# A change to a kernel

A Trainium2 kernel in raw Bass. Each change is traced through the code before it is run; then its result is given, and at the end why.

## The inputs

From the reference program:

~~~python
D_MODEL = 1024
BATCH = 1
SEQ = 512
DEPTH = 1
F32 = jnp.float32
CHUNK = 64
N_BRANCH = 4
BRANCH_WIDTH = D_MODEL
EPS = 1e-6
SSM_HEAD_DIM = 64
SSM_HEADS = BRANCH_WIDTH // SSM_HEAD_DIM
SSM_GROUPS = 4
SSM_STATE = 128
SSM_CONV = 4
SSM_XBC = BRANCH_WIDTH + 2 * SSM_GROUPS * SSM_STATE
LRU_BLOCKS = 16
LRU_BLOCK = BRANCH_WIDTH // LRU_BLOCKS
LRU_CONV = 4
LRU_C = 8.0
RET_HEADS = 8
RET_QK_DIM = 64
RET_V_DIM = BRANCH_WIDTH // RET_HEADS
RET_QK = RET_HEADS * RET_QK_DIM
ROPE_BASE = 10000.0
RWKV_HEAD = 64
RWKV_HEADS = BRANCH_WIDTH // RWKV_HEAD
RWKV_W_LORA = 64
RWKV_A_LORA = 64
RWKV_G_LORA = 128
RWKV_IN = 3 * BRANCH_WIDTH + RWKV_W_LORA + RWKV_A_LORA + RWKV_G_LORA
RWKV_LN_EPS = 64e-5
D_FF = 256 * ((8 * D_MODEL // 3 + 255) // 256)
FFN_CONV = 3
IN_SPLITS = (BRANCH_WIDTH, SSM_XBC, SSM_HEADS,
             BRANCH_WIDTH, BRANCH_WIDTH,
             RET_QK, RET_QK, BRANCH_WIDTH, BRANCH_WIDTH,
             RWKV_IN,
             N_BRANCH * D_MODEL)
def setup_inputs(seed=0):
    out = dict(first_inputs(seed))
    for name, value in second_inputs(seed + 1).items():
        if name != "x":
            out[name + "_2"] = value
    return out
def setup_inputs(seed=0):
    import zlib
    import numpy as np
    out = dict(_drawn_inputs(seed))
    spreads = {}
    factors = {'c_2': 8.0,
     'ctx_2': 8.0,
     'c_ctx_2': 8.0,
     'w_mod_2': 8.0,
     'b_mod_2': 8.0,
     'norm_mix_2': 8.0,
     'norm_ffn_2': 8.0,
     'w_in_2': 8.0,
     'conv_qkv_2': 8.0,
     'a_log_2': 8.0,
     'dt_bias_2': 8.0,
     'gdn_norm_2': 8.0,
     'na_rpb_2': 8.0,
     'w_out_2': 8.0,
     'w_router_2': 8.0,
     'w_gate_2': 8.0,
     'w_up_2': 8.0,
     'w_down_2': 8.0}
    for name, (base, spread) in spreads.items():
        noise = np.random.default_rng([zlib.crc32(name.encode()), seed]).standard_normal(out[name].shape)
        drawn = base * np.exp(spread * noise) if base else spread * noise
        out[name] = __import__('jax').numpy.asarray(drawn.astype(out[name].dtype))
    for name, factor in factors.items():
        out[name] = (out[name] * factor).astype(out[name].dtype)
    return out
~~~

## The kernel

This version passes the check below. Parts that the changes do not touch are left out, as marked.

~~~python
from contextlib import ExitStack
import numpy as np
import concourse.bass as bass
from concourse import mybir
F32 = mybir.dt.float32
ALU = mybir.AluOpType
ACT = mybir.ActivationFunctionType
AX = mybir.AxisListType
P = 128
D = 1024
KT = D // P
T = 512
TT = T // P
HT = T // 2
EPS = 1e-6
CHUNK = 64
FF = 2816
FT = FF // P
CTX = 256
PLANES = 90
H_PL = 0
MRG_PL = 8
RING_PL = 16
RING = 6
WORK = RING_PL + 2 * RING
# ... lines 26 to 113 left out
class Chain:
    def __init__(self, sem):
        self.sem, self.n = sem, 0
# ... lines 117 to 120 left out
class Core:
    def __init__(self, nc, ctx, dram):
        self.nc, self.ctx, self.dram = nc, ctx, dram
        self.phases = None
        self.arena = self.sb("arena", PLANES * T)
# ... lines 126 to 130 left out
        self.loaded = [self.sem(f"loaded{i}") for i in range(RING)]
        self.piece_done = self.sem("piece_done")
        self.pieces = 0
        self.ahead = 0
        self.plan, self.planned = [], 0
        self.act_evac = self.sem("act_evac")
        self.dve_evac = self.sem("dve_evac")
# ... lines 138 to 140 left out
        self.st_mul, self.st_cop, self.st_sumd, self.st_sump, self.st_asm, self.st_t = (
            self.sem(f"halves_{x}") for x in ("product", "copied", "sum_dve", "sum_pool", "assembled", "turned"))
        self.n_mul = self.n_cop = self.n_sumd = self.n_sump = self.n_asm = self.n_t = 0
        self.dve_chain = Chain(self.sem("dve_chain"))
        self.act_chain = Chain(self.sem("act_chain"))
        self.pool_chain = Chain(self.sem("pool_chain"))
        self.rms = [self.sem(f"rms_{s}") for s in ("squared", "summed", "inverse", "root", "ready")]
# ... lines 148 to 150 left out
    def sb(self, name, n):
        return self.ctx.enter_context(self.nc.sbuf_tensor(name, [P, n], F32))
    def sem(self, name):
        s = (self.phases or self.ctx).enter_context(self.nc.semaphore(name))
        if self.phases:
            self.used.append(s)
        return s
# ... lines 158 to 165 left out
    def pl(self, i, n=1):
        return self.arena[:, i * T:(i + n) * T]
    def col(self, name, i=0, n=1):
        a = COL_AT[name] + i
        return self.params[:, a:a + n]
    def const(self, name, n=None):
        a = CONST_AT[name]
        return self.cst[:, a:a + (n or dict(CONSTS)[name])]
    def bank(self, b):
        return self.ps[:, b, :]
def load_phase(k, moves, done=None):
    done = done or k.sem(f"moved{k.nc.next_id()}")
    with k.nc.Block() as block:
        @block.sync
        def _(sp):
            for dst, src in moves:
                sp.dma_start(dst, src).then_inc(done, 16)
            sp.wait_ge(done, 16 * len(moves))
def plan(k, step, *args, ring=False, **more):
# ... lines 185 to 197 stand in the diff
                    break
                if later is experts_phase:
                    following = [expert_source(k, *piece) for piece in expert_order()[:RING]]
                    break
            more = dict(more, following=following)
        step(*args, **more)
    k.plan.clear()
def load_following(k, sp, following):
    for i, src in enumerate(following):
        g = k.pieces_end + i
        if g >= RING:
            sp.wait_ge(k.piece_done, g - RING + 1)
        sp.dma_start(k.pl(RING_PL + 2 * (g % RING), 2)[:, :src.shape[-1]], src).then_inc(k.loaded[g % RING], 16)
class Fill:
    def __init__(self, k, fills, banks, tag):
        self.k, self.fills, self.banks = k, fills, banks
        self.piece0, self.ahead = k.pieces, k.ahead
        self.out = k.sem(f"{tag}_fill_out")
        self.step = 0
        k.pieces_end = k.pieces = self.piece0 + len(fills)
    def sync(self, sp, following):
        k = self.k
        for i, (src, _, _) in enumerate(self.fills):
# ... lines 221 to 223 left out
            if g >= RING:
                sp.wait_ge(k.piece_done, g - RING + 1)
            sp.dma_start(k.pl(RING_PL + 2 * (g % RING), 2), src).then_inc(k.loaded[g % RING], 16)
        load_following(k, sp, following)
    def products(self, pe, count):
        k = self.k
        for _ in range(min(count, KT * len(self.fills) - self.step)):
            i, q = divmod(self.step, KT)
            g = self.piece0 + i
            if q == 0:
                pe.wait_ge(k.loaded[g % RING], 16 * (g // RING + 1))
# ... lines 235 to 246 left out
def job(pieces, rhs, eng, dst, m=P, n=T, **more):
    return dict(pieces=pieces, rhs=rhs, eng=eng, dst=dst, m=m, n=n, **more)
def wtile(w, i, kt=KT):
    return [(w[i, :, a * P:min(a + 8, kt) * P], a, min(8, kt - a)) for a in range(0, kt, 8)]
def project_phase(k, jobs, following=(), beside=None, moves=(), ahead=None, side=None, halves=None, afterwards=None, tail=None):
# ... lines 252 to 254 left out
    piece0, a0, d0, c0, q0 = k.pieces, k.n_act, k.n_dve, k.n_conv, k.n_post
    last_piece, evac, na, nd, nconv, npost, np_ = [], [], 0, 0, 0, 0, 0
# ... lines 257 to 276 left out
    pieces = [p for j in jobs for p in j["pieces"]]
    k.pieces_end = piece0 + np_
# ... lines 279 to 284 left out
    def slot(g):
        return k.pl(RING_PL + 2 * (g % RING), 2)
    with nc.Block() as block:
# ... lines 288 to 384 left out
        def _(dve):
            link = lambda ins: k.dve_chain(dve, ins)
            def take(i, j):
                dve.wait_ge(k.piece_done, last_piece[i])
                src, dst, n = k.bank(i % BANKS)[0:j["m"], 0:j["n"]], j["dst"], j["n"]
                if j.get("taps"):
# ... lines 391 to 399 left out
                    ins.then_inc(k.dve_evac, 1)
                    if j.get("post"):
                        dve.wait_ge(k.dve_evac, evac[i][1])
                        nc.vector.engine_nop().then_inc(k.conv_done, 1)
                    if j.get("mul") is not None:
                        dve.wait_ge(k.dve_evac, evac[i][1])
                        dve.wait_ge(k.post_done, j["needs_n"])
                        link(nc.vector.tensor_tensor(j["mul"], j["mul"], dst, ALU.mult))
                elif j.get("gate") is not None:
                    if j.get("needs_n"):
                        dve.wait_ge(k.post_done, j["needs_n"])
                    if j["first"]:
                        nc.vector.tensor_tensor(dst, src, j["gate"], ALU.mult).then_inc(k.dve_evac, 1)
                    else:
                        nc.vector.tensor_tensor(j["gate"], src, j["gate"], ALU.mult).then_inc(k.dve_evac, 1)
                        dve.wait_ge(k.dve_evac, evac[i][1])
                        link(nc.vector.tensor_tensor(dst, dst, j["gate"], ALU.add))
                elif j.get("times") is not None:
                    nc.vector.tensor_tensor(dst, src, j["times"], ALU.mult).then_inc(k.dve_evac, 1)
                elif j.get("scale") is not None:
                    nc.vector.scalar_tensor_tensor(out=dst, in0=src, scalar=j["scale"], in1=j["add"], op0=ALU.mult,
                                                   op1=ALU.add).then_inc(k.dve_evac, 1)
                else:
                    nc.vector.tensor_tensor(dst, src, j["add"], ALU.add).then_inc(k.dve_evac, 1)
            if ahead is not None:
                ahead.dve(dve)
            for i, j in enumerate(jobs):
                if j["eng"] == "D":
                    take(i, j)
                if side is not None:
                    side.dve(dve, i)
    k.pieces += np_
    k.ahead = len(following)
    k.n_act += na
# ... lines 434 to 439 stand in the diff
        self.sums = sums
        self.c1, self.c7 = (k.pl(copies[0])[:, n * HT:(n + 1) * HT] for n in range(2))
    def x(self, s, i, n):
        v = self.k.pl(s["x"], KT).rearrange("p (q t) -> p q t", t=T)
        return v[:, 4 * i:4 * i + 4, n * HT:(n + 1) * HT]
    def t(self, s, n):
        return self.k.pl(s["t"][n] if isinstance(s["t"], tuple) else s["t"] + 2 * n, 2).rearrange("p (q t) -> p q t", t=HT)
    def sum_plane(self, s, n):
        return self.k.pl(self.sums[(4 * s + n) % len(self.sums)])
def fast_phase(k, jobs, h, following=(), beside=None, moves=(), ahead=None, afterwards=None, tail=None, side=None):
    nc = k.nc
    piece0 = k.pieces
    pieces = [j["pieces"][0] for j in jobs]
    assert all(len(j["pieces"]) == 1 for j in jobs)
    np_ = len(pieces)
    k.pieces_end = piece0 + np_
# ... lines 456 to 459 left out
    a0, d0, q0 = k.n_act, k.n_dve, k.n_post
# ... lines 461 to 480 left out
    for u in h.units:
        if u[0] == "S":
            _, i, n = u
            at = [free.pop(0) for _ in range(4)]
# ... lines 485 to 488 left out
        else:
            _, i = u
            at = free.pop(0)
# ... lines 492 to 494 left out
    product = lambda u, n: (k.st_mul, mul0 + 5 * u["s"] + 1 + ("P1", "P5", "P7", "P6", "P2").index(n))
    closing = lambda u, n: (k.piece_done, piece0 + u["i"] + 1 + ("P3", "P4").index(n))
    copied = lambda u: (k.st_cop, cop0 + u["s"] + 1)
    put_together = lambda u, n: (k.st_asm, asm0 + 5 * u["s"] + 1 + ("Q", "U3", "C22", "C12", "C21").index(n))
    turned = lambda u, n: (k.st_t, t0 + 4 * u["set"] + 1 + ("T1", "T3", "T2", "T4").index(n))
    def summed(u, n):
# ... lines 501 to 505 left out
    def slot(g):
        return k.pl(RING_PL + 2 * (g % RING), 2)
    def part(u, m, i):
        return slot(piece0 + u["i"] + m)[:, i * T:(i + 1) * T]
    def weights_in(eng, u, m):
        g = piece0 + u["i"] + m
        eng.wait_ge(k.loaded[g % RING], 16 * (g // RING + 1))
    plane = lambda u, n: h.sum_plane(u["s"], ("S1", "S3", "S2", "S4").index(n))
# ... lines 514 to 516 left out
        before = splits[u["s"] - 1] if u["s"] else None
# ... lines 518 to 534 left out
            vec.tensor_tensor(plane(u, n), plane(u, "S1"), part(u, 0, 0), ALU.subtract).then_inc(sem, 1)
# ... lines 536 to 540 left out
            vec.tensor_tensor(plane(u, n), part(u, 0, 1), plane(u, "S2"), ALU.subtract).then_inc(sem, 1)
    with nc.Block() as block:
# ... lines 543 to 565 left out
        def _(pool):
            if beside is not None:
                beside(pool)
            if h.pool:
                for n in ("S1", "S3"):
                    sum_op(pool, nc.gpsimd, splits[0], n, k.st_sump)
                for u in splits[1:]:
                    sum_op(pool, nc.gpsimd, u, "S1", k.st_sump)
                    sum_op(pool, nc.gpsimd, u, "S3", k.st_sump)
            if afterwards is not None:
                afterwards(pool)
        @block.tensor
        def _(pe):
            def halved(u, n, lhs, rhs, first=True):
                b = u["banks"][n][0]
                for q in range(4):
                    last = nc.tensor.matmul(k.bank(b)[:, 0:HT], lhs[:, q * P:(q + 1) * P], rhs[:, q, :], start=(first and q == 0), stop=(q == 3),
                                            skip_group_check=True)
# ... lines 584 to 708 left out
        def _(dve):
            link = lambda ins: k.dve_chain(dve, ins)
            started = set()
            def turn(n, only=None):
# ... lines 713 to 775 left out
                    nc.vector.tensor_tensor(dst, src, j["add"], ALU.add).then_inc(k.dve_evac, 1)
# ... lines 777 to 788 left out
            for ui, u in enumerate(units):
                later = None
                for v in units[ui + 1:ui + (4 if u["kind"] == "S" else 2)]:
                    if v["kind"] == "S" and v["s"] not in summed_units:
                        later = v
# ... lines 794 to 811 left out
                dve.wait_ge(*product(u, "P6"))
                dve.wait_ge(*copied(u))
                nc.vector.tensor_tensor(h.c1, bank("P6"), h.c1, ALU.add).then_inc(k.st_asm, 1)
                dve.wait_ge(*put_together(u, "Q"))
                nc.vector.tensor_tensor(h.c7, bank("P7"), h.c1, ALU.add).then_inc(k.st_asm, 1)
                dve.wait_ge(*put_together(u, "U3"))
                nc.vector.tensor_tensor(raw(u, 1)[:, HT:T], bank("P5"), h.c7, ALU.add).then_inc(k.st_asm, 1)
# ... lines 819 to 822 left out
                dve.wait_ge(*closing(u, "P3"))
                nc.vector.tensor_tensor(raw(u, 0)[:, HT:T], bank("P3"), h.c1, ALU.add).then_inc(k.st_asm, 1)
# ... lines 825 to 827 left out
                dve.wait_ge(*closing(u, "P4"))
                nc.vector.tensor_tensor(raw(u, 1)[:, 0:HT], bank("P4"), h.c1, ALU.add).then_inc(k.st_asm, 1)
                finish(u, 1)
    k.pieces += np_
    k.ahead = len(following)
    k.n_act += na
    k.n_dve += nd
    k.n_post += npost
    k.n_mul += 5 * ns
    k.n_cop += ns
    k.n_sumd += (2 if h.pool else 4) * ns
    k.n_sump += 2 * ns if h.pool else 0
# ... lines 840 to 851 stand in the diff
        if self.shift is not None:
            self.scaled = self.k.sem(f"norm_scaled{self.base}")
    def sync(self, sp):
        pass
    def sync_later(self, sp):
        pass
    def ready_at(self, c):
        return self.ready, self.base * KT + c + 1
    def act(self, act):
        nc = self.k.nc
        for c in range(0 if self.early else KT):
            self.square(act, c)
        act.wait_ge(self.inverse, self.base + 1)
        nc.scalar.activation(self.rt, self.inv, ACT.Sqrt).then_inc(self.root, 1)
        if self.shift is not None:
            for c in range(KT):
                act.wait_ge(self.scaled, c + 1)
                nc.scalar.activation(self.dst(c), self.dst(c), ACT.Identity, bias=self.shift(c)).then_inc(self.ready, 1)
    def square(self, act, c):
        self.src_in(act, c)
        self.k.nc.scalar.activation(self.sq(c), self.src(c), ACT.Square).then_inc(self.squared, 1)
    def add(self, pe, c):
        pe.wait_ge(self.squared, self.base * KT + c + 1)
        ins = self.k.nc.tensor.matmul(self.sums, self.k.const("ones"), self.sq(c), start=(c == 0), stop=(c == KT - 1), skip_group_check=True)
        if c == KT - 1:
            ins.then_inc(self.summed, 1)
# ... lines 878 to 882 left out
    def dve(self, dve):
        nc = self.k.nc
        link = lambda ins: self.k.dve_chain(dve, ins)
        dve.wait_ge(self.summed, self.base + 1)
# ... lines 887 to 889 left out
        for c in range(KT):
            self.src_in(dve, c)
            ins = nc.vector.scalar_tensor_tensor(out=self.dst(c), in0=self.src(c), scalar=self.weight(c), in1=self.rt, op0=ALU.mult, op1=ALU.mult)
            ins.then_inc(self.ready if self.shift is None else self.scaled, 1)
class HeadNorm:
    def __init__(self, k, planes, gates, weight, scratch):
        self.k, self.planes, self.gates, self.weight = k, planes, gates, weight
        self.sq = lambda c: k.pl(scratch + c)
        self.rows = k.pl(scratch + 4)[0:4, :]
    def begin(self):
        self.squared, self.summed, self.inverse, self.root, self.spread, self.used, self.ready = (
            self.k.sem(f"ln_{x}") for x in ("squared", "summed", "inverse", "root", "spread", "used", "ready"))
# ... lines 902 to 975 left out
class TwoNorms:
    def __init__(self, k, last, first, acc, weights):
        self.k, self.last, self.first, self.acc, self.weights = k, last, first, acc, weights
        first.src_in = lambda eng, c: eng.wait_ge(*last.ready_at(c))
        self.ready_at = first.ready_at
# ... lines 981 to 1000 left out
        for step in self.weights:
# ... lines 1002 to 1005 left out
        ins = k.nc.tensor.matmul(out[:, n:n + 1], k.pl(acc, 16)[:, i * P:(i + 1) * P], k.const("ones")[:, 0:1], start=True, stop=True)
# ... lines 1007 to 1011 left out
    link = lambda ins: k.dve_chain(dve, ins)
# ... lines 1013 to 1025 left out
    link(nc.vector.scalar_tensor_tensor(out=x, in0=y, scalar=2.0, in1=x, op0=ALU.mult, op1=ALU.add))
# ... lines 1027 to 1031 left out
def mamba_phase(k, z, xs, bt, ct, w, fills=(), following=()):
# ... lines 1033 to 1058 left out
    with nc.Block() as block:
        @block.sync
        def _(sp):
            fill.sync(sp, following)
# ... lines 1063 to 1099 left out
        def _(pe):
# ... lines 1101 to 1109 left out
            for n in range(8):
                i, part = n // 2, n % 2
# ... lines 1112 to 1160 left out
        def _(pool):
            for c in range(8):
                pool.wait_ge(y_out, c + 1)
                k.pool_chain(pool, nc.gpsimd.tensor_tensor(k.pl(y0 + c), k.pl(y0 + c), k.pl(z + c), ALU.mult))
# ... lines 1165 to 1207 left out
    k.ahead = len(following)
    return y0
def lru_phase(k, gate, xc, r, i, th, fills=(), following=()):
    nc = k.nc
    pl = k.pl
# ... lines 1213 to 1219 left out
        def _(sp):
            fill.sync(sp, following)
        @block.tensor
        def _(pe):
            fill.products(pe, KT * len(fills))
        @block.gpsimd
        def _(pool):
            for c in range(8):
                nc.gpsimd.tensor_tensor(pl(i + c), pl(i + c), pl(xc + c), ALU.mult).then_inc(x_ok, 1)
            for c in range(8):
                pool.wait_ge(h_ok, c + 1)
                k.pool_chain(pool, nc.gpsimd.tensor_tensor(pl(gate + c), pl(gate + c), pl(xc + c), ALU.mult))
# ... lines 1232 to 1260 left out
    k.ahead = len(following)
def head_norm_steps(k, block, y, sq, rows, heads, eps, tag, finish, start=0):
    nc = k.nc
    pl = k.pl
# ... lines 1265 to 1287 left out
    def _(act):
        for c in range(8):
            act.wait_ge(cen, c + 1)
            nc.scalar.activation(pl(sq + c), pl(y + c), ACT.Square).then_inc(sqd, 1)
        act.wait_ge(inv, 1)
        nc.scalar.activation(v, v, ACT.Sqrt).then_inc(root, 1)
    @block.vector
    def _(dve):
        link = lambda ins: k.dve_chain(dve, ins)
# ... lines 1297 to 1310 left out
    pl = k.pl
# ... lines 1312 to 1316 left out
    tmp = pl(w + 5)
    planes = [q + c for c in range(4)] + [kk + c for c in range(4)]
# ... lines 1319 to 1363 left out
        def _(act):
            for h in range(8):
                act.wait_ge(y_ok, h + 1)
                nc.scalar.activation(pl(y + h), k.bank(6 + h % 2), ACT.Copy).then_inc(y_out, 1)
    def finish(dve, link, c):
        link(nc.vector.scalar_tensor_tensor(out=pl(y + c), in0=pl(y + c), scalar=k.col("ret_norm", c), in1=pl(g + c), op0=ALU.mult, op1=ALU.mult))
# ... lines 1370 to 1373 left out
    pl = k.pl
    sq = lambda c: pl(w + c)
    squared, summed, rooted, made, used = (k.sem(f"v_{s}") for s in ("squared", "summed", "rooted", "made", "used"))
# ... lines 1377 to 1380 left out
        def _(pe):
            for c in range(8):
                pe.wait_ge(squared, c + 1)
                ins = nc.tensor.matmul(k.bank(6)[0:16, :], pair[:, 14 - 2 * c:30 - 2 * c], sq(c), start=(c == 0), stop=(c == 7))
            ins.then_inc(summed, 1)
            for n in range(16):
                if n >= 6:
                    pe.wait_ge(used, n - 5)
                nc.tensor.matmul(k.bank(n % 6), pl(weights + 2 * (n % 2), 2)[:, (n // 2) * P:(n // 2 + 1) * P], pl(lora), start=True, stop=True).then_inc(made, 1)
        @block.scalar
        def _(act):
            for c in range(8):
                nc.scalar.activation(sq(c), pl(kk + c), ACT.Square, scale=k.col("rwkv_k_k", c)).then_inc(squared, 1)
            act.wait_ge(summed, 1)
            nc.scalar.activation(rows, k.bank(6)[0:16, :], ACT.Sqrt).then_inc(rooted, 1)
            for n in range(16):
                act.wait_ge(made, n + 1)
                dst, bias = (pl(sg + n // 2), "rwkv_w0") if n % 2 == 0 else (pl(a + n // 2), "rwkv_a0")
                nc.scalar.activation(dst, k.bank(n % 6), ACT.Sigmoid, bias=k.col(bias, n // 2)).then_inc(used, 1)
        @block.vector
        def _(dve):
            dve.wait_ge(rooted, 1)
            k.dve_chain(dve, nc.vector.tensor_scalar(rows, rows, 1e-12, None, ALU.max))
            k.dve_chain(dve, nc.vector.reciprocal(rows, rows))
def rwkv_core_phase(k, r, kk, v, sg, a, norm, hs, w, last=()):
    nc = k.nc
    pl = k.pl
    at_plane = [w + n for n in range(16)] + [MRG_PL + n for n in range(8)] + [RING_PL + n for n in range(12)]
    own = lambda n: pl(at_plane[n])
    LT, LM, X, XT, Y = (lambda p, n=n: own(5 * (p % 2) + n) for n in range(5))
# ... lines 1411 to 1415 left out
    S = lambda n: ST[:, (n % 4) * P:(n % 4 + 1) * P]
    HS = pl(hs)[:, 0:P]
    cell = lambda h, i: slice(256 * h + 64 * i, 256 * h + 64 * i + 64)
    half = lambda q: slice(64 * q, 64 * q + 64)
# ... lines 1420 to 1430 left out
    before = lambda p: k.small[:, EC - 1 + 8 * p:EC + 7 + 8 * p].rearrange("p (i q) -> p i q", q=2)
# ... lines 1432 to 1444 left out
    cen_ok, sq_ok, inv_ok, root_ok, norm_ok, turned, weighed, rk_ok, bonus_in, bonus_ok, added = (
        k.sem(f"w_{s}") for s in ("cen_ok", "sq_ok", "inv_ok", "root_ok", "norm_ok", "turned", "weighed", "rk_ok", "bonus_in", "bonus_ok", "added"))
# ... lines 1447 to 1458 left out
    slot = lambda n: pl(a + 2 * n if n < 4 else sg + 2 * (n - 4), 2)
# ... lines 1460 to 1475 left out
        def _(sp):
            sp.wait_ge(b_made, PAIRS * len(B))
            for n, (src, _) in enumerate(last):
                sp.dma_start(slot(n), src).then_inc(gate_in[n], 16)
        @block.tensor
        def _(pe):
            def products(l, r, b):
                for i in range(TT):
                    for h, q in ((0, 0), (1, 1), (1, 0), (0, 1)):
                        t = chunk(i, q)
                        ins = nc.tensor.matmul(k.bank(b + h)[half(q), 64 * i:64 * i + 64], l[half(h), t], r[half(h), t], start=True, stop=True)
                return ins
# ... lines 1488 to 1500 left out
            def turn(src, b, by):
                for i in range(TT):
                    t = slice(i * P, (i + 1) * P)
                    if by is None:
                        ins = nc.tensor.transpose(k.bank(b)[:, t], src[:, t], k.const("ident"))
                    else:
                        ins = nc.tensor.matmul(k.bank(b)[:, t], src[:, t], by, start=True, stop=True)
                return ins
# ... lines 1509 to 1906 left out
        def _(dve):
            for step in steps:
                k.dve_chain(dve, step())
def attention_phase(k, q, kt, v, kc, vc, y, w, w2, acc, ffn_weight):
    nc = k.nc
    pl = k.pl
# ... lines 1913 to 1931 left out
        def _(sp):
            for m, (h, i) in enumerate(heads):
                if m >= 4:
                    sp.wait_ge(s_used, m - 3)
                for r in range(2):
                    row = 2 * i + r
                    sp.dma_start(B(m)[64 * r:64 * r + 64, :], k.dram["rpb"][h, :, (7 - row) * 64:(15 - row) * 64]).then_inc(b_in[m % 4], 16)
# ... lines 1939 to 1950 left out
            def turn(m):
                pe.wait_ge(p_ok, m + 1)
                if m >= 1:
                    pe.wait_ge(two_out, m)
                if m >= 2:
                    pe.wait_ge(four_out, m - 1)
                for j in range(6):
                    dst = two[:, j * P:(j + 1) * P] if j < 2 else four(m)[:, (j - 2) * P:(j - 1) * P]
                    ins = nc.tensor.transpose(dst, Sx(m)[:, j * P:(j + 1) * P], k.const("ident"))
                ins.then_inc(t_ok, 1)
# ... lines 1961 to 2017 left out
        def _(pool):
            for m in range(2 * UNITS):
                pool.wait_ge(r_ok, m + 1)
                nc.gpsimd.tensor_scalar(Sx(m), Sx(m), total(m), None, ALU.mult).then_inc(p_ok, 1)
# ... lines 2022 to 2045 left out
    def __init__(self, k, ab, cp, sp0):
        self.k, self.ab, self.sp0 = k, ab, sp0
        self.col = k.pl(cp)
        self.g, self.beta, self.cum = (self.arr(c) for c in (C_G, C_BETA, C_GC))
        self.s = [k.pl(sp0)[:, 48 * n:48 * n + 48] for n in range(3)]
        self.na, self.back = k.pl(sp0)[:, 144:152], k.pl(sp0)[:, 160:208]
        self.rows, self.sums16 = k.pl(sp0 + 1)[0:48, 0:256], k.pl(sp0 + 1)[0:48, 256:272]
        self.ends = k.pl(sp0 + 2)
        self.in_ok, self.sig, self.e_ready, self.e_done, self.g_ok = (k.sem(f"c_{x}") for x in ("in_ok", "sig", "e_ready", "e_done", "g_ok"))
        self.rows_in, self.rows_ok, self.cols_ok, self.back_ok, self.flip_ok = (
            k.sem(f"c_{x}") for x in ("rows_in", "rows_ok", "cols_ok", "back_ok", "flip_ok"))
        self.gc_ok, self.end_in, self.end_ok, self.exps = (k.sem(f"c_{x}") for x in ("gc_ok", "end_in", "end_ok", "exps"))
# ... lines 2058 to 2098 left out
        link = lambda ins: k.dve_chain(dve, ins)
# ... lines 2100 to 2117 left out
        before = sums16.rearrange("p (q b) -> p q b", b=4)[:, :, 0:3].unsqueeze(3).broadcast_to([48, 4, 3, 16])
# ... lines 2119 to 2128 left out
        for half in range(2):
# ... lines 2130 to 2139 left out
    def __init__(self, k, hc, weight, shift, qk, ck, ab, cp, at):
        self.k, self.hc, self.weight, self.shift, self.qk, self.ck, self.ab = k, hc, weight, shift, qk, ck, ab
        pl = k.pl
        self.sq = lambda c: pl(at["sq"] + c % 4)
        self.ctx_sq = lambda c: pl(at["ctx_sq"], 4)[:, c * CTX:(c + 1) * CTX]
        self.inv, self.rt = (pl(at["ctx_inv"])[:, n * CTX:(n + 1) * CTX] for n in range(2))
        self.q_rows, self.k_rows = pl(at["q_rows"])[0:8, :], pl(at["k_rows"])[0:4, 0:CTX]
        self.turn, self.cos, self.sin = pl(at["turn"]), pl(at["cos"]), pl(at["sin"])
        self.at_columns = ab, cp, at["columns"]
    def begin(self, jobs, moved, count):
        k = self.k
        self.jobs, self.moved, self.moves = jobs, moved, count
        self.columns = GdnColumns(k, *self.at_columns)
        sem = lambda name: k.sem(f"side_{name}")
        self.c_squared, self.c_summed, self.c_inverse, self.c_root, self.c_ready = (sem(f"c_{x}") for x in ("squared", "summed", "inverse", "root", "ready"))
        self.q_squared, self.q_summed, self.q_inverse, self.q_root = (sem(f"q_{x}") for x in ("squared", "summed", "inverse", "root"))
        self.q_turned, self.q_turn_used, self.q_spread, self.q_used = (sem(f"q_{x}") for x in ("turned", "turn_used", "spread", "used"))
# ... lines 2157 to 2239 left out
        link = lambda ins: k.dve_chain(dve, ins)
# ... lines 2241 to 2276 left out
def gdn_phase(k, q, kv, ctx_kv, cp, y, planes, late, fills):
    nc = k.nc
    pl = k.pl
# ... lines 2280 to 2283 left out
    at = iter(planes)
    take = lambda n: [pl(next(at)) for _ in range(n)]
    A_SET = [take(5) for _ in range(2)]
    LT, LM, X, XT, Y = (lambda g, n=n: A_SET[g % 2][n] for n in range(5))
# ... lines 2288 to 2290 left out
    S = lambda n, d: S_[2 * (n % 2) + d]
# ... lines 2292 to 2312 left out
    after = lambda g: k.const(("strictTC", "strictC")[direction(g)])
# ... lines 2314 to 2342 left out
    banks_of, users, turn, last_user = {}, {}, 0, {}
    for step in ORDER:
# ... lines 2345 to 2350 left out
    m_made, m_act, m_dve = (k.sem(f"g_m_{x}") for x in ("made", "act", "dve"))
    a_made, a_act, a_dve = (k.sem(f"g_a_{x}") for x in ("made", "act", "dve"))
# ... lines 2353 to 2376 left out
        def _(sp):
            sp.wait_ge(xv_ok, 2 * 4 + 2)
            sp.wait_ge(lm_ok, 5 * 4 + 5)
            sp.wait_ge(*out_at("QK", 5))
            for n, (src, _, _) in enumerate(fills):
                sp.dma_start(fill_planes[n], src).then_inc(fill_in, 16)
# ... lines 2383 to 2790 left out
        def _(sp):
            loads(sp)
# ... lines 2793 to 2815 left out
        def _(act):
            act.wait_ge(sub_ok, 1)
            nc.scalar.activation(lg, lg, ACT.Exp).then_inc(e_ok, 1)
            for n in range(8):
                act.wait_ge(h_ok, n + 1)
                nc.scalar.activation(htv[:, n // 2, (n % 2) * 512:(n % 2) * 512 + 512], k.bank(4 + n % 4), ACT.Copy).then_inc(h_out, 1)
# ... lines 2822 to 2857 left out
def experts_phase(k, lg, slot_t, ht, sel, xe, hid, hid_t, ye, gt, x, scale, late, norm, out, following=()):
    nc = k.nc
    pl = k.pl
# ... lines 2861 to 2863 left out
    SLOTS = EARLY + len(late)
    late_in = [k.sem(f"e_late_in{i}") for i in range(len(late))]
    def slot(g):
        n = (g - base) % SLOTS
        if n < RING:
            return k.pl(RING_PL + 2 * ((base + n) % RING), 2)
        return k.pl(k.spare[n - RING] if n < EARLY else late[n - EARLY], 2)
    def loaded(g):
        n, turn = (g - base) % SLOTS, (g - base) // SLOTS
# ... lines 2873 to 2879 left out
    k.pieces_end = base + len(order)
    H = lambda p: pl(hid + 2 * (p % 2), 2)
    HT = lambda p: pl(hid_t + 2 * (p % 2), 2)
    Y = lambda u: pl(ye + 2 * (u % 3), 2)
# ... lines 2884 to 2891 left out
    with nc.Block() as block:
# ... lines 2893 to 2927 left out
            def turn(u):
                pe.wait_ge(hid_ok, u + 1)
                if u >= 1:
                    pe.wait_ge(sc_out, 8 * min(u, PAIRS - 2))
                    pe.wait_ge(t_out, u)
                for f in range(8):
                    ins = nc.tensor.transpose(k.bank(4 + f // 4)[:, (f % 4) * P:(f % 4 + 1) * P], H(u)[:, f * P:(f + 1) * P], k.const("ident"))
                ins.then_inc(t_ok, 1)
# ... lines 2936 to 3004 left out
        def _(act):
# ... lines 3006 to 3013 left out
            def turned(u):
# ... lines 3015 to 3072 left out
    k.ahead = 0
def mod_products(k, acc, parts, slots):
# ... lines 3075 to 3102 left out
def order(k, dr, out, stage):
    if True:
        nc = k.nc
        pl = k.pl
        H = lambda c: pl(H_PL + c)
        start = FirstNorm(k, lambda c: pl(MRG_PL + c), H, lambda c: k.col("norm_mix", c), WORK + 44 - KT)
        def dump(first, n=8):
# ... lines 3110 to 3112 left out
        def convs(first, n, dst, wname, bname, taps, post=None, c0=0, nch=None):
# ... lines 3114 to 3122 left out
        def paired(n, first=0, lead=0, s=0):
# ... lines 3124 to 3126 left out
        def merge_filled(y, m, planes, raw, halves, moves=(), ahead=None):
            js = []
            for c in range(KT):
                g = pl(planes[c])
                js.append(job(wtile(dr["w_branch"], 8 * m + c), lambda q: pl(y + q), "D", pl(MRG_PL + c), gate=g,
                              first=(m == 0), raw=g if raw else None))
            plan(k, project_phase, k, js, moves=moves, ahead=ahead, halves=halves)
        def merge(y, m, halves, gates=WORK, moves=()):
            js = []
            for c in range(0, KT, 2):
                for i in (c, c + 1):
                    js.append(job(wtile(dr["w_in"], W_GATE + 8 * m + i), H, "A", pl(gates + i), func=ACT.Sigmoid, signal=True))
                for i in (c, c + 1):
                    js.append(job(wtile(dr["w_branch"], 8 * m + i), lambda q: pl(y + q), "D", pl(MRG_PL + i), gate=pl(gates + i),
                                  first=(m == 0), needs=len(js) - 2))
# ... lines 3142 to 3146 left out
        plan(k, project_phase, k, js, beside=rest_of_consts(k), ahead=start,
             halves=halved(paired(24, lead=2) + [("C", 24)], [H_PL], [WORK + 46], [WORK + 54 + n for n in range(8)] + [WORK + 24]))
        gates = [w + 22 + n for n in range(5)] + [bt, ct, bt + 1]
        plan(k, mamba_phase, k, z, xs, bt, ct, w, fills=gate_fills(0, gates))
# ... lines 3151 to 3167 left out
        plan(k, lru_phase, k, g, xc, r, i, th, fills=gate_fills(1, range(WORK + 44, WORK + 52)))
# ... lines 3169 to 3203 left out
        X = WORK
# ... lines 3205 to 3217 left out
        if stage == "mixed":
            return dump(X)
        hid, tmp, acc = WORK + 18, WORK + 40, WORK + 41
        js = []
        t = lambda c: [(k.col("ffn_conv_w", (2 - s) * 44 + c), s) for s in range(3)]
        for c in range(0, FT, 2):
            for i in (c, c + 1):
                js.append(job(wtile(dr["ffn_up"], FT + i), H, "D", pl(hid + i), taps=t(FT + i),
                              bias=k.col("ffn_conv_b", FT + i), post=silu))
            for i in (c, c + 1):
                js.append(job(wtile(dr["ffn_up"], i), H, "D", pl(tmp), taps=t(i), bias=k.col("ffn_conv_b", i),
                              mul=pl(hid + i), needs=len(js) - 2))
# ... lines 3230 to 3238 stand in the diff
    H = lambda c: pl(H_PL + c)
    mod = lambda part, c, who=0: k.mods[:, 2 * (8 * part + c) + who:2 * (8 * part + c) + who + 1]
    mods = lambda part, who: k.mods[:, 16 * part + who:16 * part + 16:2]
    SH1, SC1, GT1, SH2, SC2, GT2 = range(6)
    wl, wc, wf = (k.mods[:, 96 + 8 * n:104 + 8 * n] for n in range(3))
    mul = lambda o, part, who, name: (lambda: nc.vector.scalar_tensor_tensor(out=o, in0=mods(part, who), scalar=1.0,
                                                                             in1=k.col(name, 0, 8), op0=ALU.add, op1=ALU.mult))
    two = TwoNorms(k, last_norm,
                   Norm(k, lambda c: pl(X + c), H, lambda c: wl[:, c:c + 1], WORK + 18, shift=lambda c: mod(SH1, c)),
                   acc, [mul(wl, SC1, 0, "norm_mix_2"), mul(wc, SC1, 1, "norm_mix_2")])
    Hc = lambda c: pl(MRG_PL, 4)[:, c * CTX:(c + 1) * CTX]
    GQ, GATE, NQ, NKK, NV = WORK + 8, WORK + 20, WORK + 24, WORK + 28, WORK + 32
    CK, NKC, NVC, Y, w = WORK + 36, WORK + 40, WORK + 42, WORK + 44, WORK + 52
    ab = k.small[:, 128:128 + 96].rearrange("p (t m) -> p t m", m=16)
    half = lambda base, c: pl(base + c // 2)[:, (c % 2) * CTX:(c % 2 + 1) * CTX]
# ... lines 3254 to 3291 left out
    ht, ye, sel, xe, gt, hid = WORK + 16, WORK + 8, WORK + 14, WORK + 24, WORK + 28, WORK + 32
# ... lines 3293 to 3301 left out
def layout(a):
# ... lines 3303 to 3339 left out
    first = np.clip(q - 8, 0, 48)
# ... lines 3341 to 3380 left out
~~~

## The check

Each version is built for the chip and then run in the instruction-level simulator with its race detector on. The run must end, and the outputs must be finite and agree with the reference within bounds. A version can fail by a data race, a semaphore race, a deadlock, NaN or inf, wrong values, a read of memory that it has not written, or a refusal by the build. The simulator fills memory that was never written with NaN and refuses most reads of bytes that still belong to an earlier tile. The race detector takes semaphore waits and drains, with what follows from them, as order. Queue order serves between TensorE's matmuls and transposes, except in the row-tile case below; on another engine it does not order a compute instruction's write after an earlier compute instruction's read, whatever the distance. It also counts as data races, when nothing orders them, two engines on one PSUM bank and 32-partition quadrant, reads included; two matmuls from different row tiles of one tiling mode into one bank and quadrant; and two Pool instructions in which different Q7 cores both read or both write the same 16 partitions, the cores being counted from each operand's start partition. A wait on an engine's compute instruction covers its earlier compute instructions. Most reads of SBUF or PSUM bytes last written under another tensor's name are refused, padding included.

## Change 1, to the kernel above

~~~diff
--- before.py
+++ after.py
@@ -185,13 +185,16 @@
     k.plan.append((step, args, more, ring))
 def run_plan(k):
     for n, (step, args, more, _) in enumerate(k.plan):
-        if step is project_phase or step is experts_phase or "fills" in more:
+        if step is project_phase or step is down_phase or step is experts_phase or "fills" in more:
             following = []
             for later, a, extra, ring in k.plan[n + 1:]:
                 if ring:
                     break
                 if later is project_phase:
                     following = [p[0] for j in a[1] for p in j["pieces"]][:RING]
+                    break
+                if later is down_phase:
+                    following = down_pieces(a[1])[:RING]
                     break
                 if "fills" in extra:
                     following = [f[0] for f in extra["fills"]][:RING]
@@ -434,6 +437,190 @@
     k.n_dve += nd
     k.n_conv += nconv
     k.n_post += npost
+def down_pieces(jobs):
+    return [jobs[c + m]["pieces"][p][0] for c in range(0, len(jobs), 2) for p in range(len(jobs[0]["pieces"])) for m in range(2)]
+def down_phase(k, jobs, planes, turned, sums, copies, following=(), beside=None, tail=None):
+    nc = k.nc
+    piece0, d0 = k.pieces, k.n_dve
+    counts = [p[2] // 2 for p in jobs[0]["pieces"]]
+    first = [p[1] for p in jobs[0]["pieces"]]
+    NP = len(counts)
+    PAIRS_ = len(jobs) // 2
+    STEPS = PAIRS_ * NP
+    pieces = down_pieces(jobs)
+    k.pieces_end = piece0 + len(pieces)
+    made, summed, turn_ok, copied, mixed = (k.sem(f"down_{x}") for x in ("made", "summed", "turned", "copied", "mixed"))
+    c1, c7 = (k.pl(copies)[:, n * HT:(n + 1) * HT] for n in range(2))
+    PRODUCTS = ("P1", "P2", "P5", "P7", "P6", "P3", "P4")
+    FREES = {"P3": 1, "P4": 2}
+    SUMS = ("S1", "S3", "S2", "S4")
+    TURNS = ("T3", "T1", "T2", "T4")
+    def product(s, n):
+        if n in FREES:
+            return k.piece_done, piece0 + 2 * s + FREES[n]
+        return made, 5 * s + PRODUCTS.index(n) + 1
+    def sum_in(s, n):
+        return summed, 4 * s + SUMS.index(n) + 1
+    def turn_in(p, n):
+        return turn_ok, 4 * p + TURNS.index(n) + 1
+    def slot(g):
+        return k.pl(RING_PL + 2 * (g % RING), 2)
+    def weights_in(eng, s, m):
+        g = piece0 + 2 * s + m
+        eng.wait_ge(k.loaded[g % RING], 16 * (g // RING + 1))
+    def part(s, m, i):
+        n = counts[s % NP] * P
+        return slot(piece0 + 2 * s + m)[:, i * n:(i + 1) * n]
+    def plane(s, n):
+        at = (4 * s + SUMS.index(n)) % len(sums)
+        return k.pl(sums[at])[:, 0:counts[s % NP] * P]
+    def x(p, i, n):
+        v = k.pl(planes + first[p] + counts[p] * i, counts[p]).rearrange("p (q t) -> p q t", t=T)
+        return v[:, :, n * HT:(n + 1) * HT]
+    def t(p, n):
+        if n == "T1":
+            return x(p, 0, 1)
+        return k.pl(turned[n][p], 2)[:, 0:counts[p] * HT].rearrange("p (q t) -> p q t", t=HT)
+    def half(u, n):
+        i = PRODUCTS.index(n)
+        bank, h = (6, u % 2) if n == "P4" else (3 * (u % 2) + i // 2, i % 2)
+        return k.bank(bank)[:, h * HT:(h + 1) * HT]
+    def opens(n):
+        return PRODUCTS.index(n) % 2 == 0
+    evac = lambda c: (k.dve_evac, d0 + c + 1)
+    USED_BY = {"S1": "P5", "S3": "P7", "S2": "P6", "S4": "P3"}
+    with nc.Block() as block:
+        @block.sync
+        def _(sp):
+            for i, src in enumerate(pieces):
+                g = piece0 + i
+                if i < k.ahead:
+                    continue
+                if g >= RING:
+                    sp.wait_ge(k.piece_done, g - RING + 1)
+                sp.dma_start(slot(g)[:, :src.shape[-1]], src).then_inc(k.loaded[g % RING], 16)
+            load_following(k, sp, following)
+        if beside is not None:
+            block.gpsimd(beside)
+        @block.tensor
+        def _(pe):
+            def products(s, n, lhs, rhs):
+                u, p = divmod(s, NP)
+                for q in range(counts[p]):
+                    ins = nc.tensor.matmul(half(u, n), lhs[:, q * P:(q + 1) * P], rhs[:, q, :], start=(p == 0 and q == 0 and opens(n)),
+                                           stop=(p == NP - 1 and q == counts[p] - 1), skip_group_check=True)
+                ins.then_inc(k.piece_done if n in FREES else made, 1)
+            for s in range(STEPS):
+                u, p = divmod(s, NP)
+                if p == 0 and u >= 2:
+                    pe.wait_ge(*evac(2 * u - 3))
+                weights_in(pe, s, 0)
+                products(s, "P1", part(s, 0, 0), x(p, 0, 0))
+                products(s, "P2", part(s, 0, 1), x(p, 1, 0))
+                pe.wait_ge(*sum_in(s, "S1"))
+                pe.wait_ge(*turn_in(p, "T1"))
+                products(s, "P5", plane(s, "S1"), t(p, "T1"))
+                pe.wait_ge(*sum_in(s, "S3"))
+                products(s, "P7", plane(s, "S3"), t(p, "T3"))
+                pe.wait_ge(*sum_in(s, "S2"))
+                pe.wait_ge(*turn_in(p, "T2"))
+                products(s, "P6", plane(s, "S2"), t(p, "T2"))
+                pe.wait_ge(*sum_in(s, "S4"))
+                products(s, "P3", plane(s, "S4"), x(p, 1, 1))
+                pe.wait_ge(*turn_in(p, "T4"))
+                if p == 0 and u >= 1:
+                    pe.wait_ge(*evac(2 * u - 1))
+                weights_in(pe, s, 1)
+                products(s, "P4", part(s, 1, 1), t(p, "T4"))
+                if tail is not None and u >= 1 and p == 0:
+                    tail.add(pe, 2 * u - 2)
+                    tail.add(pe, 2 * u - 1)
+            if tail is not None:
+                tail.add(pe, 2 * PAIRS_ - 2)
+                tail.add(pe, 2 * PAIRS_ - 1)
+        @block.scalar
+        def _(act):
+            for u in range(PAIRS_):
+                act.wait_ge(*product(NP * u + NP - 1, "P2"))
+                if u >= 1:
+                    act.wait_ge(*evac(2 * u - 1))
+                nc.scalar.activation(c1, half(u, "P1"), ACT.Copy).then_inc(copied, 1)
+                if tail is not None:
+                    for c in (2 * u, 2 * u + 1):
+                        act.wait_ge(*evac(c))
+                        tail.square(act, c)
+        @block.vector
+        def _(dve):
+            link = lambda ins: k.dve_chain(dve, ins)
+            add = lambda o, a, b: nc.vector.tensor_tensor(o, a, b, ALU.add)
+            take = lambda o, a, b: nc.vector.tensor_tensor(o, a, b, ALU.subtract)
+            def sums_of(s, n):
+                at = 4 * s + SUMS.index(n) - len(sums)
+                if at >= 0:
+                    dve.wait_ge(*product(at // 4, USED_BY[SUMS[at % 4]]))
+                if n in ("S1", "S3"):
+                    weights_in(dve, s, 1)
+                if n == "S1":
+                    add(plane(s, n), part(s, 1, 0), part(s, 1, 1)).then_inc(summed, 1)
+                if n == "S3":
+                    weights_in(dve, s, 0)
+                    take(plane(s, n), part(s, 0, 0), part(s, 1, 0)).then_inc(summed, 1)
+                if n == "S2":
+                    dve.wait_ge(*sum_in(s, "S1"))
+                    take(plane(s, n), plane(s, "S1"), part(s, 0, 0)).then_inc(summed, 1)
+                if n == "S4":
+                    dve.wait_ge(*sum_in(s, "S2"))
+                    take(plane(s, n), part(s, 0, 1), plane(s, "S2")).then_inc(summed, 1)
+            def turn(p, n):
+                if n == "T3":
+                    take(t(p, n), x(p, 1, 1), x(p, 0, 1)).then_inc(turn_ok, 1)
+                if n == "T1":
+                    dve.wait_ge(*turn_in(p, "T3"))
+                    take(t(p, n), x(p, 0, 1), x(p, 0, 0)).then_inc(turn_ok, 1)
+                if n == "T2":
+                    dve.wait_ge(*turn_in(p, "T1"))
+                    take(t(p, n), x(p, 1, 1), t(p, "T1")).then_inc(turn_ok, 1)
+                if n == "T4":
+                    dve.wait_ge(*turn_in(p, "T2"))
+                    take(t(p, n), x(p, 1, 0), t(p, "T2")).then_inc(turn_ok, 1)
+            def put_together(u):
+                s = NP * u + NP - 1
+                dst = lambda m, n: jobs[2 * u + m]["dst"][:, n * HT:(n + 1) * HT]
+                dve.wait_ge(copied, u + 1)
+                link(add(dst(0, 0), dst(0, 0), c1))
+                link(add(dst(0, 0), half(u, "P2"), dst(0, 0)))
+                dve.wait_ge(*product(s, "P7"))
+                link(add(dst(0, 1), half(u, "P5"), dst(0, 1)))
+                link(add(dst(1, 1), half(u, "P5"), dst(1, 1)))
+                dve.wait_ge(*product(s, "P3"))
+                link(add(c1, half(u, "P6"), c1))
+                link(add(c7, half(u, "P7"), c1))
+                link(add(dst(0, 1), dst(0, 1), c1))
+                link(add(dst(1, 1), dst(1, 1), c7))
+                link(add(dst(1, 0), dst(1, 0), c7))
+                add(dst(0, 1), half(u, "P3"), dst(0, 1)).then_inc(k.dve_evac, 1)
+                dve.wait_ge(*product(s, "P4"))
+                add(dst(1, 0), half(u, "P4"), dst(1, 0)).then_inc(k.dve_evac, 1)
+                dve.wait_ge(*evac(2 * u + 1))
+            for s in range(STEPS + 1):
+                if s < NP:
+                    turn(s, "T3")
+                    turn(s, "T1")
+                if s < STEPS:
+                    sums_of(s, "S1")
+                    sums_of(s, "S3")
+                if s < NP:
+                    turn(s, "T2")
+                if s < STEPS:
+                    sums_of(s, "S2")
+                    sums_of(s, "S4")
+                if s < NP:
+                    turn(s, "T4")
+                if s >= 1 and s % NP == 0:
+                    put_together(s // NP - 1)
+    k.pieces += len(pieces)
+    k.ahead = len(following)
+    k.n_dve += len(jobs)
 class Halves:
     def __init__(self, k, units, sets, sums, copies, pool=True):
         self.k, self.units, self.sets, self.pool = k, units, sets, pool
@@ -840,12 +1027,12 @@
     k.n_asm += 5 * ns
     k.n_t += 4 * len(h.sets)
 class Norm:
-    def __init__(self, k, src, dst, weight, scratch, bank=7, n=T, shift=None, early=False):
+    def __init__(self, k, src, dst, weight, scratch, bank=7, n=T, shift=None, early=False, squares=KT):
         self.k, self.src, self.dst, self.weight, self.shift, self.n, self.early = k, src, dst, weight, shift, n, early
         self.base = k.n_rms
         k.n_rms += 1
         self.sums = k.bank(bank)[:, 0:n]
-        self.sq = lambda c: k.pl(scratch + c)[:, 0:n]
+        self.sq = lambda c: k.pl(scratch + c % squares)[:, 0:n]
         self.inv, self.rt = k.pl(scratch + KT)[:, 0:n], k.pl(scratch + KT + 1)[:, 0:n]
         self.squared, self.summed, self.inverse, self.root, self.ready = k.rms
     def begin(self):
@@ -3230,9 +3417,10 @@
         up = Halves(k, [u for i in range(0, 40, 4) for u in (("C", i), ("C", i + 1), ("S", i + 2, 0))] + [("C", i) for i in range(40, 44)], [dict(x=H_PL, t=WORK + 8)], [MRG_PL + 4 + n for n in range(4)] + [WORK + 59], [WORK + 60],
                     pool=False)
         plan(k, project_phase, k, js, beside=mod_products(k, acc, range(0, 4), 2), ahead=ffn_norm, halves=up)
-        last_norm = Norm(k, lambda c: pl(X + c), lambda c: pl(X + c), lambda c: k.col("norm_final", c), WORK + 8, early=True)
-        plan(k, project_phase, k, [job(wtile(dr["ffn_down"], c, FT), lambda q: pl(hid + q), "D", pl(X + c), add=pl(X + c)) for c in range(KT)],
-             beside=mod_products(k, acc, range(4, 6), 4), tail=last_norm)
+        last_norm = Norm(k, lambda c: pl(X + c), lambda c: pl(X + c), lambda c: k.col("norm_final", c), WORK + 8, early=True, squares=2)
+        plan(k, down_phase, k, [job(wtile(dr["ffn_down"], c, FT), lambda q: pl(hid + q), "D", pl(X + c)) for c in range(KT)], hid,
+             dict(T2=(H_PL, H_PL + 2, WORK + 10), T3=(H_PL + 4, H_PL + 6, WORK + 12), T4=(MRG_PL + 4, MRG_PL + 6, WORK + 14)),
+             [tmp] + [acc + n for n in range(16, 20)], acc + 20, beside=mod_products(k, acc, range(4, 6), 2), tail=last_norm)
         second_block(k, dr, out, stage, X, dump, acc, last_norm)
 def second_block(k, dr, out, stage, X, dump, acc, last_norm):
     nc, pl = k.nc, k.pl
~~~

### Trace

1. Hunks in order.
- `run_plan`: adds `down_phase` to both the prefetching and prefetched steps.
- `down_pieces`/`down_phase`: new. It creates five semaphores `down_*` and uses banks 0-6, the ring, sum planes, turned planes, one copy plane, `k.dve_evac` and `k.piece_done`.
- `Norm`: adds `squares=KT`, and the square plane becomes `scratch + c % squares`.
- `order`: `last_norm` takes `squares=2`. The down projection becomes `down_phase`, and `mod_products` goes from 4 slots to 2.

2. Prefetch and shapes. `a[1]` is `jobs`, since the arguments are `k, jobs, hid, ...`. `wtile(..., 22)` gives (0,8), (8,8), (16,6), so `counts` = 4,4,3, `first` = 0,8,16, NP = 3, STEPS = 12 and there are 24 pieces. `down_pieces` orders them c, p, m, so piece 2s+m belongs to step s. The first six are prefetched into slots of `k.pieces_end + i`, and `if i < k.ahead: continue` skips them. Piece widths are 1024 and 768, and the destination is cut by `:src.shape[-1]`. `part(2, m, 1)` is columns 384:768, inside the loaded 768. Closed.

3. Algebra. With A = weight blocks and B = input blocks: S1=A21+A22, S3=A11-A21, S2=S1-A11, S4=A12-S2. T3=B22-B12, T1=B12-B11, T2=B22-T1, T4=B21-T2. C11=P1+P2. C12=P1+P6+P5+P3. C22=P1+P6+P7+P5. C21=P1+P6+P7+P4, where the sign of T4 makes P4 a plus. `put_together` adds exactly these onto dst. K splits match: for p=2, i=1 `x` begins at `hid+19`, and the weights at columns 384. The sums over p are linear. The values agree.

4. T1 in place. It overwrites `x(p,0,1)`. Does anything still need B12? T3 does, and `dve.wait_ge(*turn_in(p, "T3"))` precedes the overwrite. P1, P2 and P3 read B11, B21 and B22, which are never written. P7 reads T3 without its own wait, but the T1 wait (4p+2) covers T3 (4p+1). Later units reuse the T planes unchanged.

5. PSUM bits. Bank pairs are P1/P2, P5/P7, P6/P3 at 3*(u%2)+0,1,2. P4 is alone in bank 6, half u%2. `opens` is true for P1, P5, P6, P4 at p=0, q=0. The partner's first matmul finds cleared bits and overwrites, as the Trainium skill's PSUM page describes for groups on disjoint columns. P4 of u+1 clears bits over the other half, whose sum is finished. `tail` uses bank 7. Accumulation is sound.

6. Bank conflicts. ACT reads P1 after P2 of the last step, when both bank partners have finished. DVE reads P2 only after `copied`. It reads P5 after P7, P6/P7/P3 after P3, and P4 after P4. PE refills banks 0-2 at u=2 after `evac(1)` = d0+2; at u=3 `evac(3)` guards banks 3-5. P4 at u=1 waits `evac(1)` before touching bank 6. ACT's P1 read reaches this through `copied`, DVE and `evac`. No conflict.

7. Sum planes: five planes, with at = 4s+index-5. S3(1) reuses S1(0): it waits P5(0), and the DVE read by S2(0) was waited for in S4(0). S2(1) reuses S3(0) after P7(0). S4(1) reuses S2(0) after P6(0), and its `sum_in(1,"S2")` wait (7) covers S4(0)'s read. S1(2) reuses S4(0) after P3(0). At s=11, S4 waits at=42, that is S2(10), P6(10). Every cycle closes by semaphore, not by queue order.

8. Ring. Piece 2s is freed by P3, which waited for S4 and hence all earlier sums. Piece 2s+1 is freed by P4. Piece 6 waits one `piece_done`, that is P3(0); piece 23 waits for 18, that is P4(8). DVE's loaded waits pass before P5/P7, so no later increment can serve them. Closed.

9. Deadlock. At s=3 DVE does S1..S4, needing P3(1), P5(2), P7(2), P6(2), none of which needs unit 0's evacuation. Then `put_together(0)` runs. PE in step 3 does P1..P3 into banks 3-5 and stops at `evac(1)` before P4, which DVE supplies from `copied` 1 and P3/P4 of step 2. At s=6 PE waits `evac(1)`, long met. At s=12 only `put_together(3)` remains. ACT's copy u=1 waits `evac(1)` and P2(5). Does the tail block? `tail.add(0)` at step 3 follows P4(3), and its squares need only `evac(0)`, `evac(1)`. Progress holds.

10. `put_together` order. Are the reads of `c1` finished before ACT writes it again? The writer waits `evac(2u-1)`, after all of them. Each dependent add goes through `link`; lines 117 to 120 of `Chain` are left out. dst(0) is complete at `evac(2u)`: dst(0,0) is linked earlier and dst(0,1) carries the increment. DVE increments total 8, equal to `k.n_dve += len(jobs)`.

11. Two square planes. Square c=2 overwrites plane 0, which add(0) reads. Square 2 waits `evac(2)`. DVE issues that after P3(5), which follows add(0) and add(1) of step 3 on TensorE, and a wait on an engine's compute instruction covers its earlier compute instructions. Square 6 is likewise behind add(4) in step 9 by P3(11). Closed.

12. Plane map, WORK=28. X is 28-35, squares 36-37, T2/T3/T4 third pieces 38-43, inv/rt 44-45, hid 46-67, tmp 68, acc 69-84, sums 85-88, copy 89, with PLANES = 90. The other turned pieces use 0-7 (H, no longer needed here) and 12-15. Nothing printed overlaps, and c1 occupies the first half of plane 89, c7 the second. All of these are written before being read.

13. `mod_products` on Pool: could its slots meet planes 85-89 or 12-15? The body is left out. Four 2-plane slots at acc+16 would exceed 90. The up phase kept MRG_PL+4..7 beside 2 slots, which fits slots at MRG_PL+2n, and the reduction to 2 frees exactly 12-15. This remains unproved.

14. Operands: every DVE instruction has at most one PSUM input, writes are fp32, and the matmul outputs of P1 to P7 are 256 columns in one bank. Legal.

15. Weighing. No printed line yields a fault. The riskiest new access is the square-plane reuse, closed by `act.wait_ge(*evac(c))` behind P3. The remaining doubt is the unseen scratch of `mod_products`, where an overlap would be a data race. The forecast is a pass.

Verdict before the run: it passes the check (chance of passing: 79 in 100).

### Result

The version passed the check. It also gave the right result on a Trainium2 chip.

## Why change 1 passed

A near version failed with a data race:

~~~text
RaceCondition: Single-core race (core 0)
WRITE(arena) without proper synchronization with prior op READ(arena) which is PE instruction #6737, but this WRITE is only synchronized with PE instructions through #6736. The current op is SDMA packets on HWDGE queue of SP (qSPDynamicHW) engines 0,1,2,3,4,5,6,7,8,9,10,11,12,13,14,15 (#277 on engine 0).
Prior Instruction I-15969 :  PE Matmult wait:S[loaded4]>=608 out=[dt.float32@ps_set:[[4096, 128], [1, 256]]] in=[dt.float32@arena_set+23552:[[46080, 128], [1, 256]], dt.float32@arena_set+12288:[[46080, 128], [1, 128]]] start_tensor_calc=True stop_tensor_calc=False tile_size=(128, 128) tile_position=(0, 0) 
[cut]
~~~

From that version to this one (the hunks that bear on the fault; 4 others are left out):

~~~diff
--- before.py
+++ after.py
@@ -453,8 +453,11 @@
     c1, c7 = (k.pl(copies)[:, n * HT:(n + 1) * HT] for n in range(2))
     PRODUCTS = ("P1", "P2", "P5", "P7", "P6", "P3", "P4")
+    FREES = {"P3": 1, "P4": 2}
     SUMS = ("S1", "S3", "S2", "S4")
     TURNS = ("T3", "T1", "T2", "T4")
     def product(s, n):
-        return made, 7 * s + PRODUCTS.index(n) + 1
+        if n in FREES:
+            return k.piece_done, piece0 + 2 * s + FREES[n]
+        return made, 5 * s + PRODUCTS.index(n) + 1
     def sum_in(s, n):
         return summed, 4 * s + SUMS.index(n) + 1
@@ -505,8 +508,7 @@
                 u, p = divmod(s, NP)
                 for q in range(counts[p]):
-                    ins = nc.tensor.matmul(half(u, n), lhs[:, q * P:(q + 1) * P], rhs[:, q, :], start=(p == 0 and q == 0 and opens(u, n)),
+                    ins = nc.tensor.matmul(half(u, n), lhs[:, q * P:(q + 1) * P], rhs[:, q, :], start=(p == 0 and q == 0 and opens(n)),
                                            stop=(p == NP - 1 and q == counts[p] - 1), skip_group_check=True)
-                ins.then_inc(made, 1)
-                return ins
+                ins.then_inc(k.piece_done if n in FREES else made, 1)
             for s in range(STEPS):
                 u, p = divmod(s, NP)
@@ -526,10 +528,9 @@
                 pe.wait_ge(*sum_in(s, "S4"))
                 products(s, "P3", plane(s, "S4"), x(p, 1, 1))
-                nc.tensor.nop().then_inc(k.piece_done, 1)
                 pe.wait_ge(*turn_in(p, "T4"))
+                if p == 0 and u >= 1:
+                    pe.wait_ge(*evac(2 * u - 1))
                 weights_in(pe, s, 1)
                 products(s, "P4", part(s, 1, 1), t(p, "T4"))
-                pe.wait_ge(*product(s, "P4"))
-                nc.tensor.nop().then_inc(k.piece_done, 1)
                 if tail is not None and u >= 1 and p == 0:
                     tail.add(pe, 2 * u - 2)
~~~

The easiest place to break is the weight ring. A load into slot `g % RING` waits only for `piece_done`, so that count must mean the PE reads have finished. `ins.then_inc(k.piece_done if n in FREES else made, 1)` puts the count on the last matmul of P3 and of P4. Since `FREES` moves two products off `made`, `product` counts five per step. P3 also waited for S4, so the DVE reads of the first piece are finished.

In the near version `nc.tensor.nop().then_inc(k.piece_done, 1)` followed P3 with no wait on P3. The Trainium skill's PSUM page states that a nop's increment can fire while earlier matmuls are in flight.

The message fits. The read matmul has weights at 12288 = 24 * 512, plane 24, slot 4; its moving operand at 23552 = 46 * 512 is `x(0, 0, 0)`. It is therefore P1's first matmul, for piece 608 / 16 - 1 = 37 turns on, 37 * 6 + 4 = 226. The write is likely piece 232 into the same slot, released by that nop. Coverage stopping one instruction short of #6737 fits: piece 226 is the down phase's `piece0`, so that matmul is the phase's first, and up to that nop TensorE has waited on none of its own products. The rule comes from the skill page; the detector's message agrees with it.

The trace in hindsight. The forecast was right. Step 8 decided it: piece 2s is released by P3, piece 2s+1 by P4, and the waits for pieces 6 and 23 recount to P3(0) and P4(8). It did not quote the increment on the last matmul, which is what the near version lacked. Step 10 left `Chain` open and step 13 guessed at the `mod_products` slots, both left-out lines; the pass shows no race from either under the checker, and the right result on the chip raised no doubt about them.

To carry over. When a new TensorE phase releases ring slots to DMA, check that each release increment sits on the last matmul that reads the slot or on a later matmul (here P3, which follows P1 and P2, the readers of the first piece), or follows a wait for it or an explicit drain. An increment on a trailing nop does not show that the reads are complete.
